# A change to a kernel

A Trainium2 kernel in raw Bass. Each change is traced through the code before it is run; then its result is given, and at the end why.

## The inputs

From the reference program:

~~~python
D_MODEL = 1024
BATCH = 1
SEQ = 1024
DEPTH = 1
HEAD_DIM = 64
N_Q_HEADS = D_MODEL // HEAD_DIM
N_KV_HEADS = 2
GQA_GROUP = N_Q_HEADS // N_KV_HEADS
WINDOW = 128
ATTN_WIDTH = N_Q_HEADS * HEAD_DIM
KV_WIDTH = N_KV_HEADS * HEAD_DIM
N_BUCKETS = 32
MAX_DISTANCE = 128
SGU_WIDTH = D_MODEL
SGU_GROUPS = 8
SGU_GROUP_DIM = SGU_WIDTH // SGU_GROUPS
CHUNK = 128
N_BRANCHES = 2
EPS = 1e-6
NEG_INF = -1e30
SPLITS = (ATTN_WIDTH, KV_WIDTH, KV_WIDTH, ATTN_WIDTH, SGU_WIDTH, SGU_WIDTH, SGU_WIDTH, D_MODEL, D_MODEL)
IN_COLS = 2 * ATTN_WIDTH + 2 * KV_WIDTH + 3 * SGU_WIDTH + N_BRANCHES * D_MODEL
kernel_name = "hybrid_swa_sink_gmlp_gated_block"
_drawn_inputs = setup_inputs
def setup_inputs(seed: int = 0) -> dict:
    key = jax.random.key(seed)
    ks = jax.random.split(key, 16)
    f32 = jnp.float32
    nrm = lambda k, shape, s: jax.random.normal(k, shape, f32) * s
    return {
        "x": nrm(ks[0], (BATCH, SEQ, D_MODEL), 1.0),
        "rel_bias": nrm(ks[1], (N_BUCKETS, N_Q_HEADS), 0.5),
        "pre_norm": 1.0 + nrm(ks[2], (DEPTH, D_MODEL), 0.05),
        "post_norm": 1.0 + nrm(ks[3], (DEPTH, D_MODEL), 0.05),
        "w_in": nrm(ks[4], (DEPTH, D_MODEL, IN_COLS), D_MODEL ** -0.5),
        "sinks": nrm(ks[5], (DEPTH, N_Q_HEADS), 0.5),
        "sgu_ln_g": 1.0 + nrm(ks[6], (DEPTH, SGU_WIDTH), 0.05),
        "sgu_ln_b": nrm(ks[7], (DEPTH, SGU_WIDTH), 0.02),
        "w_spatial": nrm(ks[8], (DEPTH, SGU_GROUPS, CHUNK, CHUNK), CHUNK ** -0.5),
        "b_spatial": 1.0 + nrm(ks[9], (DEPTH, SGU_GROUPS, CHUNK), 0.1),
        "w_branch_a": nrm(ks[10], (DEPTH, ATTN_WIDTH, D_MODEL), ATTN_WIDTH ** -0.5),
        "w_branch_b": nrm(ks[11], (DEPTH, SGU_WIDTH, D_MODEL), SGU_WIDTH ** -0.5),
        "w_out": nrm(ks[12], (DEPTH, D_MODEL, D_MODEL), D_MODEL ** -0.5),
    }
def setup_inputs(seed=0):
    import zlib
    import numpy as np
    out = dict(_drawn_inputs(seed))
    spreads = {}
    factors = {'sinks': 8.0, 'sgu_ln_g': 2.929, 'sgu_ln_b': 7.314}
    for name, (base, spread) in spreads.items():
        noise = np.random.default_rng([zlib.crc32(name.encode()), seed]).standard_normal(out[name].shape)
        drawn = base * np.exp(spread * noise) if base else spread * noise
        out[name] = __import__('jax').numpy.asarray(drawn.astype(out[name].dtype))
    for name, factor in factors.items():
        out[name] = (out[name] * factor).astype(out[name].dtype)
    return out
~~~

## The kernel

This version passes the check below. Parts that the changes do not touch are left out, as marked.

~~~python
import numpy as np
import concourse.bass as bass
from concourse import mybir
from contextlib import ExitStack
P = 128
D_MODEL = 1024
SEQ = 1024
HEAD_DIM = 64
N_HEADS = D_MODEL // HEAD_DIM
N_KV = 2
KT = D_MODEL // P
NT = SEQ // P
HALF = 512
N_BUCKETS = 32
MAX_DISTANCE = 128
WINDOW = 128
EPS = 1e-6
NEG_INF = -1e30
PAIRS = N_HEADS // 2
PAIRS_PER_KV = PAIRS // N_KV
Q_COL = 0
K_COL = Q_COL + D_MODEL
V_COL = K_COL + N_KV * HEAD_DIM
GA_COL = V_COL + N_KV * HEAD_DIM
U_COL = GA_COL + D_MODEL
VB_COL = U_COL + D_MODEL
GB_COL = VB_COL + D_MODEL
MGA_COL = GB_COL + D_MODEL
MGB_COL = MGA_COL + D_MODEL
N_U = NT
N_MB = N_U + 2 * KT
N_KVU = N_MB + 2 * KT
N_ATT = N_KVU + 2
N_YA = N_ATT + 3 * PAIRS
N_OUT = N_YA + KT
BIAS_ROW = 3 * P
# ... lines 37 to 44 left out
    def __init__(self, eng, sem):
        self.eng, self.sem, self.base, self.k = eng, sem, 0, 0
# ... lines 47 to 50 left out
    def at(self, base):
        self.base, self.k = base, 0
def build(nc, x, rel_bias, pre_norm, post_norm, w_in, sinks, sgu_ln_g, sgu_ln_b,
# ... lines 54 to 57 left out
    ACT = mybir.ActivationFunctionType
    ALU = mybir.AluOpType
# ... lines 60 to 63 left out
    mix_d = nc.dram_tensor("mix_d", [KT, P, SEQ], f32)
    acc_d = nc.dram_tensor("acc_d", [KT, P, SEQ], f32)
    sig_d = nc.dram_tensor("sig_d", [KT, P, SEQ], f32)
    bias_d = nc.dram_tensor("bias_d", [N_HEADS, BIAS_ROW], f32)
    skew_d = nc.dram_tensor("skew_d", [N_HEADS, P, BIAS_ROW], f32)
    with ExitStack() as ctx:
        def sb(name, shape, dt=f32, scope=ctx):
            return scope.enter_context(nc.sbuf_tensor(name, shape, dt))
        def sem(name):
            return ctx.enter_context(nc.semaphore(name))
        ht_hi = sb("ht_hi", [P, KT * SEQ], f32r)
        ht_lo = sb("ht_lo", [P, KT * SEQ], f32r)
        g_hi = sb("g_hi", [P, KT * SEQ], f32r)
        g_lo = sb("g_lo", [P, KT * SEQ], f32r)
        raw = [sb(f"raw{b}", [P, 1024]) for b in range(2)]
        w_hi = [sb(f"w_hi{b}", [P, 1024], f32r) for b in range(2)]
        w_lo = [sb(f"w_lo{b}", [P, 1024], f32r) for b in range(2)]
        buf_t = sb("buf_t", [P, SEQ])
        buf_a = sb("buf_a", [P, SEQ])
        buf_b = sb("buf_b", [P, SEQ])
        junk = sb("junk", [P, SEQ], bf16)
        ident = sb("ident", [P, P])
        neg_half = sb("neg_half", [P, 1])
        ssq = sb("ssq", [P, 2])
        msq = sb("msq", [P, 2])
        rstd = sb("rstd", [P, 2])
        bn6 = sb("bn6", [P, 12])
        mean_var = sb("mean_var", [P, 2])
# ... lines 92 to 106 left out
            pre_b = sb("pre_b", [P, D_MODEL], f32, s0)
# ... lines 108 to 113 left out
            ws_hi = sb("ws_hi", [P, KT * P], f32r, s0)
            ws_lo = sb("ws_lo", [P, KT * P], f32r, s0)
# ... lines 116 to 129 left out
        acc = [ctx.enter_context(nc.psum_tensor(f"acc{b}", [P, 1024], f32)) for b in range(2)]
        ps_t = ctx.enter_context(nc.psum_tensor("ps_t", [P, 1024], f32))
        ps_m = ctx.enter_context(nc.psum_tensor("ps_m", [P, 1024], f32))
        ps_s, ps_p = ps_t[:, 0:512], ps_t[:, 512:1024]
        raw_in = [sem(f"raw_in{b}") for b in range(2)]
        hi_done, lo_done = sem("hi_done"), sem("lo_done")
        unit_done = sem("unit_done")
        acc_free = [sem(f"acc_free{b}") for b in range(2)]
        x_in = [sem(f"x_in{b}") for b in range(2)]
        pre_in, ln_in, bs_in, wsp_in = sem("pre_in"), sem("ln_in"), sem("bs_in"), sem("wsp_in")
# ... lines 140 to 144 left out
        hs_hi, hs_lo = sem("hs_hi"), sem("hs_lo")
        ht_in = [sem(f"ht_in{b}") for b in range(2)]
        vb_in = [sem(f"vb_in{b}") for b in range(4)]
        wsh_ok, wsl_ok = sem("wsh_ok"), sem("wsl_ok")
        vg_ok, var_ok, lnr_ok, vn_ok = sem("vg_ok"), sem("var_ok"), sem("lnr_ok"), sem("vn_ok")
        vnh_ok, vnl_ok = sem("vnh_ok"), sem("vnl_ok")
        mix_done, mix_ok = sem("mix_done"), sem("mix_ok")
        mix_out = [sem(f"mix_out{b}") for b in range(2)]
        mix_in, gelu_ok, gate_t_ok, um_ok, prod_ok = sem("mix_in"), sem("gelu_ok"), sem("gate_t_ok"), sem("um_ok"), sem("prod_ok")
        ghi_ok, g_ready = sem("ghi_ok"), sem("g_ready")
# ... lines 155 to 166 left out
        post_in, xr_in = sem("post_in"), [sem(f"xr_in{b}") for b in range(2)]
        mt_hi, mt_lo = sem("mt_hi"), sem("mt_lo")
        osq_ok, oms_ok, ors_ok, y_ok = sem("osq_ok"), sem("oms_ok"), sem("ors_ok"), sem("y_ok")
        y_out = [sem(f"y_out{b}") for b in range(2)]
        dve_own, pool_own, waited = sem("dve_own"), sem("pool_own"), sem("waited")
        block = ctx.enter_context(nc.Block())
        def stand_alone(eng):
            eng.sem_inc(waited, 1)
        def tile(buf, i, n=SEQ):
            return buf[:, bass.ds(i * n, n)]
        def col3(buf, i):
            return buf[:, :].rearrange("p (k s) -> p k s", k=KT)[:, :, bass.ds(i * P, P)]
        def k3(buf):
            return buf[:, :].rearrange("p (k s) -> p k s", k=KT)
        land = (raw[0], raw[1], buf_t, buf_a)
        def half(c, i=0, s=0):
            return c // 2 + (s // 2) * i if s else c // 2
        @block.sync
        def _(sp):
            def load_raw(n, b, src, col):
                sp.wait_ge(hi_done, n - 1)
                stand_alone(sp)
                sp.wait_ge(lo_done, n - 1)
                stand_alone(sp)
                sp.dma_start(raw[b][:, :].rearrange("p (k c) -> p k c", c=P),
                             src[:, :, bass.ds(col, P)]).then_inc(raw_in[b], 16)
            def load_x(t, b):
                sp.dma_start(x_b[b][:, :], x[0, bass.ds(t * P, P), :]).then_inc(x_in[b], 16)
            def load_vb(k):
                if k >= 4:
                    sp.wait_ge(hi_done, k - 3)
                    sp.wait_ge(lo_done, k - 3)
                sp.dma_start(land[k % 4][:, :], w_in_t[:, k, VB_COL:VB_COL + D_MODEL]).then_inc(vb_in[k % 4], 16)
            def copy_h(t, b):
                sp.wait_ge(hs_lo, t + 1)
                stand_alone(sp)
                for src, dst in ((w_hi[b], ht_hi), (w_lo[b], ht_lo)):
                    sp.dma_start(col3(dst, t).bitcast(f32), k3(src).bitcast(f32)).then_inc(ht_in[b], 16)
            load_x(0, 0)
            load_vb(0)
            sp.dma_start(pre_b[:, :], pre_norm[0:1, :].to_broadcast([P, D_MODEL])).then_inc(pre_in, 16)
            load_vb(1)
            sp.dma_start(buf_b[:, :].rearrange("p (g s) -> p g s", g=KT),
                         w_spatial[0].rearrange("g t s -> t g s")).then_inc(wsp_in, 16)
# ... lines 211 to 225 left out
            def next_x(t, b):
                sp.wait_ge(tr_done, t)
                load_x(t, b)
                copy_h(t - 2, b)
            next_x(2, 0)
            next_x(3, 1)
            load_raw(N_U, 0, w_in_t, U_COL)
            load_raw(N_U + 1, 1, w_in_t, GB_COL)
            with sp.Fori(2, NT // 2) as i:
                for b in range(2):
# ... lines 236 to 286 left out
            for s in range(8):
                r, hf, kk = N_OUT + s, s // 4, s % 4
                sp.wait_ge(hi_done, r - 1)
                sp.wait_ge(lo_done, r - 1)
                sp.dma_start(raw[r % 2][:, :].rearrange("p (k c) -> p k c", k=2),
                             w_out_t[:, 2 * kk:2 * kk + 2, hf * HALF:(hf + 1) * HALF]).then_inc(raw_in[r % 2], 16)
            sp.wait_ge(acc_free[1], N_OUT // 2)
            sp.dma_start(buf_t[:, :], post_norm[0:1, :].to_broadcast([P, D_MODEL])).then_inc(post_in, 16)
            def load_res(t, b):
                sp.dma_start(x_r[b][:, :], x[0, bass.ds(t * P, P), :]).then_inc(xr_in[b], 16)
            def store(t, b):
                sp.wait_ge(y_ok, t + 1)
                sp.dma_start(out[0, bass.ds(t * P, P), :], (buf_a, buf_b)[b][:, :]).then_inc(y_out[b], 16)
            load_res(0, 0)
            load_res(1, 1)
            with sp.Fori(0, NT // 2 - 1) as i:
                for b in range(2):
                    store(2 * i + b, b)
                    load_res(2 * i + b + 2, b)
            store(NT - 2, 0)
            store(NT - 1, 1)
            for b in range(2):
                sp.wait_ge(y_out[b], 16 * NT // 2)
        @block.tensor
        def _(pe):
            def products(b, lh, ll, rh, rl):
                ops = []
                for k in range(KT):
# ... lines 315 to 320 left out
            def run(ops):
                last = None
                for o, l, r, a, z in ops:
                    last = nc.tensor.matmul(o, l, r, start=a, stop=z, skip_group_check=True)
                return last
            def start_unit(n, hn, b):
                pe.wait_ge(lo_done, n + 1)
                pe.wait_ge(acc_free[b], hn)
            def unit(n, hn, b, rh, rl):
                start_unit(n, hn, b)
                run(products(b, w_hi[b], w_lo[b], rh, rl)).then_inc(unit_done, 1)
            def transpose_h(t, b):
                pe.wait_ge(h_ok, t + 1)
                for k in range(KT):
                    last = nc.tensor.transpose(ps_t[:, k * P:(k + 1) * P], x_b[b][:, k * P:(k + 1) * P], ident[:, :])
                last.then_inc(tr_done, 1)
            def mix(t):
                pe.wait_ge(vnl_ok, t + 1)
                for g in range(KT):
                    c = slice(g * P, (g + 1) * P)
                    nc.tensor.matmul(ps_m[:, c], vn_hi[:, c], ws_hi[:, c], start=True, stop=False, skip_group_check=True)
                    nc.tensor.matmul(ps_m[:, c], vn_hi[:, c], ws_lo[:, c], start=False, stop=False, skip_group_check=True)
                    last = nc.tensor.matmul(ps_m[:, c], vn_lo[:, c], ws_hi[:, c], start=False, stop=True, skip_group_check=True)
                last.then_inc(mix_done, 1)
            def vb_unit(t, b, more=True):
                pe.wait_ge(hs_lo, t + 1)
                ops = products(b, w_hi[b], w_lo[b], g_hi, g_lo)
                if more:
                    run(ops[:20])
                    transpose_h(t + 1, 1 - b)
                    ops = ops[20:]
                run(ops).then_inc(unit_done, 1)
            pe.wait_ge(const_ok, 1)
            transpose_h(0, 0)
            pe.wait_ge(wsp_ok, 1)
            pe.wait_ge(hs_lo, 1)
            for g in range(KT):
                c = slice(g * P, (g + 1) * P)
                last = nc.tensor.transpose(ps_t[:, c], buf_b[:, c], ident[:, :])
            last.then_inc(tr_done, 1)
            ops = products(0, w_hi[0], w_lo[0], g_hi, g_lo)
            for k in range(KT):
                pe.wait_ge(lo_done, k + 1)
                last = run(ops[6 * k:6 * k + 6])
                if k == KT - 2:
                    pe.wait_ge(wsl_ok, 1)
                    transpose_h(1, 1)
            last.then_inc(unit_done, 1)
            with pe.Fori(0, NT // 2 - 1) as i:
                for b in (1, 0):
                    t = 2 * i + 2 - b
                    vb_unit(t, b)
                    mix(t - 1)
            vb_unit(NT - 1, 1, more=False)
            mix(NT - 2)
            for b in range(2):
                pe.wait_ge(ht_in[b], 16 * NT)
            unit(N_U, half(N_U), 0, ht_hi, ht_lo)
            mix(NT - 1)
            unit(N_U + 1, half(N_U), 1, ht_hi, ht_lo)
            with pe.Fori(1, KT) as g:
                for b in range(2):
                    unit(N_U + b + 2 * g, half(N_U, g, 2), b, ht_hi, ht_lo)
            with pe.Fori(0, KT) as j:
                unit(N_MB + 2 * j, half(N_MB, j, 2), 0, ht_hi, ht_lo)
                pe.wait_ge(g_ready, KT)
                unit(N_MB + 1 + 2 * j, half(N_MB, j, 2), 1, g_hi, g_lo)
            unit(N_KVU, half(N_KVU), 0, ht_hi, ht_lo)
# ... lines 389 to 395 left out
            def pair(kv, p, i, c, r, final=False):
# ... lines 397 to 436 left out
                def start_ya(j):
                    start_unit(N_YA + j, half(N_YA), j)
                    if j == 0:
                        pe.wait_ge(g_ready, 2 * KT - 1)
# ... lines 441 to 443 left out
                          (lambda: start_unit(n0 + 2, half(c + 2, i, 6), r), ops_m, True)]
                if final:
                    ya = [products(j, w_hi[j], w_lo[j], g_hi, g_lo) for j in range(2)]
                    beside += [(lambda: start_ya(0), ya[0][:-6], False), (lambda: start_ya(1), ya[1][:-6], False)]
                else:
                    beside.append((lambda: start_unit(n0 + 3, half(c + 3, i, 6), 1 - r), ops_a, True))
                at = [18 + 12 * k for k in range(11)]
                m = 0
                for start, ops, ends in beside:
                    start()
                    for n, op in enumerate(ops):
                        if m in at:
                            k = at.index(m)
# ... lines 457 to 463 left out
                        m += 1
                    if ends:
                        last.then_inc(unit_done, 1)
                if final:
                    pe.wait_ge(g_ready, 2 * KT)
                    for j in range(2):
                        run(ya[j][-6:]).then_inc(unit_done, 1)
            pe.wait_ge(klo_ok, 1)
            with pe.Fori(0, PAIRS_PER_KV // 2) as i:
                for r in range(2):
# ... lines 474 to 479 left out
            with pe.Fori(1, KT // 2) as i:
                for b in range(2):
                    unit(N_YA + b + 2 * i, half(N_YA, i, 2), b, g_hi, g_lo)
            def out_half(t, b, hf, first=False):
                rh, rl = ((wo_hi, wo_lo) if hf == 0 else (g_hi[:, 0:KT * HALF], g_hi[:, KT * HALF:2 * KT * HALF]))
                for k in range(KT):
                    if first and k % 2 == 0:
                        pe.wait_ge(lo_done, N_OUT + 4 * hf + k // 2 + 1)
                    if first and hf == 0 and k == KT - 1:
                        pe.wait_ge(mt_hi, 2)
                        pe.wait_ge(mt_lo, 2)
                    for l, r, kind in ((w_hi[b], rh, 0), (w_hi[b], rl, 1), (w_lo[b], rh, 2)):
                        last = nc.tensor.matmul(acc[b][:, hf * HALF:(hf + 1) * HALF], l[:, k * P:(k + 1) * P],
                                                r[:, k * HALF:(k + 1) * HALF], start=(k == 0 and kind == 0),
                                                stop=(k == KT - 1 and kind == 2), skip_group_check=True)
                return last
            def out_start(t, i, b):
                pe.wait_ge(mt_hi, t + 2)
                pe.wait_ge(mt_lo, t + 2)
                pe.wait_ge(acc_free[b], half(N_OUT, i, 2))
            pe.wait_ge(mt_hi, 1)
            pe.wait_ge(mt_lo, 1)
            pe.wait_ge(acc_free[0], half(N_OUT))
            out_half(0, 0, 0, True)
            out_start(1, 0, 1)
            out_half(1, 1, 0)
            out_half(0, 0, 1, True).then_inc(unit_done, 1)
            out_half(1, 1, 1).then_inc(unit_done, 1)
            with pe.Fori(1, NT // 2) as i:
                for b in range(2):
                    out_start(2 * i + b, i, b)
                    out_half(2 * i + b, b, 0)
                    out_half(2 * i + b, b, 1).then_inc(unit_done, 1)
        @block.scalar
        def _(act):
            def split_hi(n, hn, b, dst=None):
                act.wait_ge(raw_in[b], 16 * (hn + 1 - N_U // 2))
                act.wait_ge(unit_done, n - 1)
                nc.scalar.activation(w_hi[b][:, :] if dst is None else dst, raw[b][:, :], ACT.Copy).then_inc(hi_done, 1)
            def vb_hi(k):
                act.wait_ge(vb_in[k % 4], 16 * (k // 4 + 1))
                nc.scalar.activation(tile(g_hi, k), land[k % 4][:, :], ACT.Copy).then_inc(hi_done, 1)
            def square_x(t, ht, b):
                act.wait_ge(x_in[b], 16 * (ht + 1))
                nc.scalar.activation(junk[:, :], x_b[b][:, :], ACT.Square, accum_out=ssq[:, b:b + 1]).then_inc(ssq_ok, 1)
            def h_hi(t, n_tr, b):
                act.wait_ge(tr_done, n_tr)
                nc.scalar.activation(w_hi[b][:, :], ps_t[:, :], ACT.Copy).then_inc(hs_hi, 1)
            def gelu_v(t, b):
                act.wait_ge(unit_done, t + 1)
                nc.scalar.activation(buf_a[:, :], acc[b][:, :], ACT.Gelu).then_inc(acc_free[b], 1)
            def vn_split(t):
                act.wait_ge(vn_ok, t + 1)
                nc.scalar.activation(vn_hi[:, :], buf_a[:, :], ACT.Copy).then_inc(vnh_ok, 1)
            for b in range(2):
                act.sem_inc(mix_out[b], 16)
            act.sem_inc(spill_out, 16)
            square_x(0, 0, 0)
            vb_hi(0)
            h_hi(0, 1, 0)
            vb_hi(1)
            act.wait_ge(tr_done, 2)
            nc.scalar.activation(ws_hi[:, :], ps_t[:, :], ACT.Copy).then_inc(wsh_ok, 1)
            vb_hi(2)
            vb_hi(3)
            square_x(1, 0, 1)
            for k in range(4, KT):
                vb_hi(k)
            h_hi(1, 3, 1)
            act.wait_ge(lo_done, KT)
            gelu_v(0, 0)
            with act.Fori(0, NT // 2 - 1) as i:
                for b in (1, 0):
# ... lines 553 to 686 left out
            def split_out(s):
                r = N_OUT + s
                act.wait_ge(raw_in[r % 2], 16 * (r // 2 + 1 - N_U // 2))
                if s >= 4:
                    act.wait_ge(unit_done, N_OUT)
                nc.scalar.activation(tile(wo_hi if s < 4 else g_hi, s % 4), raw[r % 2][:, :], ACT.Copy).then_inc(hi_done, 1)
            def tile_hi(t, b, k0=0, k1=KT):
                act.wait_ge(unit_done, N_OUT + t - 1)
                nc.scalar.activation(w_hi[b][:, k0 * P:k1 * P].rearrange("p (k s) -> p k s", k=k1 - k0),
                                     ht_hi[:, :].bitcast(f32).rearrange("p (k s) -> p k s", k=KT)[:, k0:k1, bass.ds(t * P, P)],
                                     ACT.Copy).then_inc(mt_hi, 1)
# ... lines 698 to 703 left out
            split_out(3)
            act.wait_ge(mhi_ok, KT - 1)
            tile_hi(0, 0, 0, KT - 1)
            merged_hi(KT - 1)
            def square_out(t, b):
                if isinstance(t, int):
                    act.wait_ge(osq_ok, t)
                else:
                    act.wait_ge(mt_hi, t + 3)
                act.wait_ge(unit_done, N_OUT + t + 1)
                nc.scalar.activation(junk[:, :], acc[b][:, :], ACT.Square, accum_out=ssq[:, b:b + 1]).then_inc(osq_ok, 1)
            act.wait_ge(mhi_ok, KT)
            tile_hi(0, 0, KT - 1, KT)
            tile_hi(1, 1)
            for s in range(4, 8):
                split_out(s)
            with act.Fori(0, NT // 2 - 1) as i:
                for b in range(2):
                    square_out(2 * i + b, b)
                    tile_hi(2 * i + b + 2, b)
            square_out(NT - 2, 0)
            square_out(NT - 1, 1)
        @block.gpsimd
        def _(pool):
            def split_lo(n, b):
                pool.wait_ge(hi_done, n + 1)
                nc.gpsimd.tensor_tensor(w_lo[b][:, :], raw[b][:, :], w_hi[b][:, :].bitcast(f32), ALU.subtract).then_inc(lo_done, 1)
            def split_lo_to(n, b, dst, hi):
                pool.wait_ge(hi_done, n + 1)
# ... lines 733 to 747 left out
            rsqrt_h(0, 0)
            pool.wait_ge(wsp_in, 16)
            nc.gpsimd.affine_select(out=buf_b[:, :].rearrange("p (g s) -> p g s", g=KT),
                                    in_=buf_b[:, :].rearrange("p (g s) -> p g s", g=KT), compare_op=ALU.is_ge, fill=0.0,
                                    base=0, pattern=[[0, KT], [-1, P]], channel_multiplier=1).then_inc(wsp_ok, 1)
            rsqrt_h(1, 1)
            with pool.Fori(0, NT // 2 - 1) as i:
                for b in (1, 0):
                    t = 2 * i + 2 - b
                    rsqrt_h(t + 1, 1 - b)
# ... lines 758 to 811 left out
            def split_out(s):
                r = N_OUT + s
                if s < 4:
                    split_lo_to(r, r % 2, tile(wo_lo, s), tile(wo_hi, s))
                else:
                    split_lo_to(r, r % 2, tile(g_hi, s), tile(g_hi, s - 4))
            for s in range(4):
                split_out(s)
            def rsqrt_out(t, b):
                pool.wait_ge(oms_ok, t + 1)
                nc.gpsimd.tensor_tensor(rstd[:, b:b + 1], msq[:, b:b + 1], neg_half[:, :], ALU.pow).then_inc(ors_ok, 1)
            for s in range(4, 8):
                split_out(s)
            with pool.Fori(0, NT // 2) as i:
                for b in range(2):
                    rsqrt_out(2 * i + b, b)
        @block.vector
        def _(dve):
            own = Chain(dve, dve_own)
            def mean_sq(t, b):
                dve.wait_ge(ssq_ok, t + 1)
                nc.vector.tensor_scalar(msq[:, b:b + 1], ssq[:, b:b + 1], 1.0 / D_MODEL, EPS, ALU.mult, ALU.add).then_inc(msq_ok, 1)
            def norm_h(t, b):
                dve.wait_ge(rstd_ok, t + 1)
                nc.vector.scalar_tensor_tensor(out=x_b[b][:, :], in0=x_b[b][:, :], scalar=rstd[:, b:b + 1],
                                               in1=pre_b[:, :], op0=ALU.mult, op1=ALU.mult).then_inc(h_ok, 1)
            def h_lo(t, b):
                dve.wait_ge(hs_hi, t + 1)
                nc.vector.tensor_tensor(w_lo[b][:, :], ps_t[:, :], w_hi[b][:, :].bitcast(f32), ALU.subtract).then_inc(hs_lo, 1)
            def mix_read(t, ht, b):
                dve.wait_ge(mix_done, t + 1)
                dve.wait_ge(mix_out[b], 16 * (ht + 1))
                nc.vector.tensor_tensor(mix_b[b][:, :], ps_m[:, :], bs_b[:, :], ALU.add).then_inc(mix_ok, 1)
            def layer_norm(t, ht, b):
# ... lines 846 to 855 left out
                own.link(nc.vector.tensor_tensor(buf_a[:, :], buf_a[:, :], lng_b[:, :], ALU.mult))
                nc.vector.tensor_tensor(buf_a[:, :], buf_a[:, :], lnb_b[:, :], ALU.add).then_inc(vn_ok, 1)
            LN_LINKS = 4
            def vb_lo(k):
                dve.wait_ge(hi_done, k + 1)
                nc.vector.tensor_tensor(tile(g_lo, k), land[k % 4][:, :], tile(g_hi, k).bitcast(f32), ALU.subtract).then_inc(lo_done, 1)
            mean_sq(0, 0)
            dve.wait_ge(pre_in, 16)
            norm_h(0, 0)
            vb_lo(0)
            h_lo(0, 0)
            vb_lo(1)
            dve.wait_ge(wsh_ok, 1)
            nc.vector.tensor_tensor(ws_lo[:, :], ps_t[:, :], ws_hi[:, :].bitcast(f32), ALU.subtract).then_inc(wsl_ok, 1)
            vb_lo(2)
            vb_lo(3)
            mean_sq(1, 1)
            norm_h(1, 1)
            for k in range(4, KT):
                vb_lo(k)
            h_lo(1, 1)
            dve.wait_ge(ln_in, 32)
            dve.wait_ge(bs_in, 16)
            with dve.Fori(0, NT // 2 - 1) as i:
                own.at(2 * LN_LINKS * i)
                for b in (1, 0):
                    t = 2 * i + 2 - b
                    mean_sq(t + 1, 1 - b)
                    norm_h(t + 1, 1 - b)
                    layer_norm(t - 1, i, 1 - b)
                    h_lo(t + 1, 1 - b)
                    mix_read(t - 1, i, 1 - b)
            own.at(LN_LINKS * (NT - 2))
            layer_norm(NT - 2, NT // 2 - 1, 0)
            mix_read(NT - 2, NT // 2 - 1, 0)
            layer_norm(NT - 1, NT // 2 - 1, 1)
            mix_read(NT - 1, NT // 2 - 1, 1)
            with dve.Fori(0, KT) as g:
                dve.wait_ge(acc_free[0], half(N_U + 2, g, 2))
                dve.wait_ge(mix_in, 16 * (g + 1))
                nc.vector.tensor_tensor(buf_a[:, :], buf_a[:, :], buf_b[:, :], ALU.mult).then_inc(um_ok, 1)
                dve.wait_ge(gate_t_ok, g + 1)
                nc.vector.scalar_tensor_tensor(out=buf_t[:, :], in0=buf_t[:, :], scalar=1.0, in1=acc[1][:, :],
# ... lines 899 to 996 left out
            def tile_lo(t, b, k0=0, k1=KT):
                dve.wait_ge(unit_done, N_OUT + t - 1)
                nc.vector.tensor_copy(w_lo[b][:, k0 * P:k1 * P].rearrange("p (k s) -> p k s", k=k1 - k0),
                                      ht_lo[:, :].bitcast(f32).rearrange("p (k s) -> p k s", k=KT)[:, k0:k1, bass.ds(t * P, P)]
                                      ).then_inc(mt_lo, 1)
# ... lines 1002 to 1014 left out
            merge(KT - 2, KT // 2 - 1, 0)
            dve.wait_ge(g_ready, 3 * KT - 1)
            tile_lo(0, 0, 0, KT - 1)
            merge(KT - 1, KT // 2 - 1, 1)
            dve.wait_ge(g_ready, 3 * KT)
            tile_lo(0, 0, KT - 1, KT)
            tile_lo(1, 1)
            dve.wait_ge(post_in, 16)
            def out_tile(t, b, ht, first):
                y = (buf_a, buf_b)[b]
                dve.wait_ge(osq_ok, t + 1)
                nc.vector.tensor_scalar(msq[:, b:b + 1], ssq[:, b:b + 1], 1.0 / D_MODEL, EPS, ALU.mult, ALU.add).then_inc(oms_ok, 1)
                if not first:
                    dve.wait_ge(y_out[b], 16 * ht)
                dve.wait_ge(ors_ok, t + 1)
                nc.vector.scalar_tensor_tensor(out=y[:, :], in0=acc[b][:, :], scalar=rstd[:, b:b + 1], in1=buf_t[:, :],
                                               op0=ALU.mult, op1=ALU.mult).then_inc(acc_free[b], 1)
                dve.wait_ge(acc_free[b], N_OUT // 2 + 1 + ht)
                dve.wait_ge(xr_in[b], 16 * (ht + 1))
                nc.vector.tensor_tensor(y[:, :], y[:, :], x_r[b][:, :], ALU.add).then_inc(y_ok, 1)
            out_tile(0, 0, 0, True)
            tile_lo(2, 0)
            out_tile(1, 1, 0, True)
            tile_lo(3, 1)
            with dve.Fori(1, NT // 2 - 1) as i:
                for b in range(2):
                    out_tile(2 * i + b, b, i, False)
                    tile_lo(2 * i + b + 2, b)
            for b in range(2):
                out_tile(NT - 2 + b, b, NT // 2 - 1, False)
INPUTS = ("x", "rel_bias", "pre_norm", "post_norm", "w_in", "sinks", "sgu_ln_g", "sgu_ln_b", "w_spatial",
          "b_spatial", "w_branch_a", "w_branch_b", "w_out")
def kernel(**inputs):
# ... lines 1048 to 1051 left out
    for name in INPUTS:
        a = np.ascontiguousarray(inputs[name])
        arrays["in_" + name] = a
        args.append(nc.dram_tensor("in_" + name, a.shape, mybir.dt.from_np(a.dtype), kind="ExternalInput").ap())
    args.append(nc.dram_tensor("out", inputs["x"].shape, mybir.dt.float32, kind="ExternalOutput").ap())
# ... lines 1057 to 1060 left out
~~~

## The check

Each version is built for the chip and then run in the instruction-level simulator with its race detector on. The run must end, and the outputs must be finite and agree with the reference within bounds. A version can fail by a data race, a semaphore race, a deadlock, NaN or inf, wrong values, a read of memory that it has not written, or a refusal by the build. The simulator fills memory that was never written with NaN and refuses most reads of bytes that still belong to an earlier tile. The race detector takes semaphore waits and drains, with what follows from them, as order. Queue order serves between TensorE's matmuls and transposes, except in the row-tile case below; on another engine it does not order a compute instruction's write after an earlier compute instruction's read, whatever the distance. It also counts as data races, when nothing orders them, two engines on one PSUM bank and 32-partition quadrant, reads included; two matmuls from different row tiles of one tiling mode into one bank and quadrant; and two Pool instructions in which different Q7 cores both read or both write the same 16 partitions, the cores being counted from each operand's start partition. A wait on an engine's compute instruction covers its earlier compute instructions. Most reads of SBUF or PSUM bytes last written under another tensor's name are refused, padding included.

## Change 1, to the kernel above

~~~diff
--- before.py
+++ after.py
@@ -85,6 +85,7 @@
         ident = sb("ident", [P, P])
         neg_half = sb("neg_half", [P, 1])
         ssq = sb("ssq", [P, 2])
+        ssq_h = sb("ssq_h", [P, 2])
         msq = sb("msq", [P, 2])
         rstd = sb("rstd", [P, 2])
         bn6 = sb("bn6", [P, 12])
@@ -145,6 +146,7 @@
         hs_hi, hs_lo = sem("hs_hi"), sem("hs_lo")
         ht_in = [sem(f"ht_in{b}") for b in range(2)]
         vb_in = [sem(f"vb_in{b}") for b in range(4)]
+        vb_lo_dve, vb_lo_pool = sem("vb_lo_dve"), sem("vb_lo_pool")
         wsh_ok, wsl_ok = sem("wsh_ok"), sem("wsl_ok")
         vg_ok, var_ok, lnr_ok, vn_ok = sem("vg_ok"), sem("var_ok"), sem("lnr_ok"), sem("vn_ok")
         vnh_ok, vnl_ok = sem("vnh_ok"), sem("vnl_ok")
@@ -168,6 +170,7 @@
         mt_hi, mt_lo = sem("mt_hi"), sem("mt_lo")
         osq_ok, oms_ok, ors_ok, y_ok = sem("osq_ok"), sem("oms_ok"), sem("ors_ok"), sem("y_ok")
         y_out = [sem(f"y_out{b}") for b in range(2)]
+        wo_lo_dve, half_done, yw_ok, ssum_ok = sem("wo_lo_dve"), sem("half_done"), sem("yw_ok"), sem("ssum_ok")
         dve_own, pool_own, waited = sem("dve_own"), sem("pool_own"), sem("waited")
         block = ctx.enter_context(nc.Block())
         def stand_alone(eng):
@@ -179,6 +182,18 @@
         def k3(buf):
             return buf[:, :].rearrange("p (k s) -> p k s", k=KT)
         land = (raw[0], raw[1], buf_t, buf_a)
+        vb_by_pool = (2, 4, 6)
+        vb_by_dve = tuple(k for k in range(KT) if k not in vb_by_pool)
+        def wait_wo(eng, s):
+            if s in (5, 7):
+                eng.wait_ge(wo_lo_dve, 1 if s == 5 else 2)
+            else:
+                eng.wait_ge(lo_done, N_OUT + (s if s < 5 else 5) + 1)
+        def wait_vb_lo(eng, k):
+            if k in vb_by_pool:
+                eng.wait_ge(vb_lo_pool, vb_by_pool.index(k) + 1)
+            else:
+                eng.wait_ge(vb_lo_dve, vb_by_dve.index(k) + 1)
         def half(c, i=0, s=0):
             return c // 2 + (s // 2) * i if s else c // 2
         @block.sync
@@ -194,8 +209,7 @@
                 sp.dma_start(x_b[b][:, :], x[0, bass.ds(t * P, P), :]).then_inc(x_in[b], 16)
             def load_vb(k):
                 if k >= 4:
-                    sp.wait_ge(hi_done, k - 3)
-                    sp.wait_ge(lo_done, k - 3)
+                    wait_vb_lo(sp, k - 4)
                 sp.dma_start(land[k % 4][:, :], w_in_t[:, k, VB_COL:VB_COL + D_MODEL]).then_inc(vb_in[k % 4], 16)
             def copy_h(t, b):
                 sp.wait_ge(hs_lo, t + 1)
@@ -203,8 +217,8 @@
                 for src, dst in ((w_hi[b], ht_hi), (w_lo[b], ht_lo)):
                     sp.dma_start(col3(dst, t).bitcast(f32), k3(src).bitcast(f32)).then_inc(ht_in[b], 16)
             load_x(0, 0)
+            sp.dma_start(pre_b[:, :], pre_norm[0:1, :].to_broadcast([P, D_MODEL])).then_inc(pre_in, 16)
             load_vb(0)
-            sp.dma_start(pre_b[:, :], pre_norm[0:1, :].to_broadcast([P, D_MODEL])).then_inc(pre_in, 16)
             load_vb(1)
             sp.dma_start(buf_b[:, :].rearrange("p (g s) -> p g s", g=KT),
                          w_spatial[0].rearrange("g t s -> t g s")).then_inc(wsp_in, 16)
@@ -229,6 +243,8 @@
                 copy_h(t - 2, b)
             next_x(2, 0)
             next_x(3, 1)
+            wait_vb_lo(sp, 4)
+            wait_vb_lo(sp, 5)
             load_raw(N_U, 0, w_in_t, U_COL)
             load_raw(N_U + 1, 1, w_in_t, GB_COL)
             with sp.Fori(2, NT // 2) as i:
@@ -287,7 +303,10 @@
             for s in range(8):
                 r, hf, kk = N_OUT + s, s // 4, s % 4
                 sp.wait_ge(hi_done, r - 1)
-                sp.wait_ge(lo_done, r - 1)
+                if s < 2:
+                    sp.wait_ge(lo_done, r - 1)
+                else:
+                    wait_wo(sp, s - 2)
                 sp.dma_start(raw[r % 2][:, :].rearrange("p (k c) -> p k c", k=2),
                              w_out_t[:, 2 * kk:2 * kk + 2, hf * HALF:(hf + 1) * HALF]).then_inc(raw_in[r % 2], 16)
             sp.wait_ge(acc_free[1], N_OUT // 2)
@@ -297,6 +316,11 @@
             def store(t, b):
                 sp.wait_ge(y_ok, t + 1)
                 sp.dma_start(out[0, bass.ds(t * P, P), :], (buf_a, buf_b)[b][:, :]).then_inc(y_out[b], 16)
+            def store_last():
+                for hf in range(2):
+                    sp.wait_ge(y_ok, NT + hf)
+                    cols = slice(hf * HALF, (hf + 1) * HALF)
+                    sp.dma_start(out[0, SEQ - P:SEQ, cols], buf_b[:, cols]).then_inc(y_out[1], 16)
             load_res(0, 0)
             load_res(1, 1)
             with sp.Fori(0, NT // 2 - 1) as i:
@@ -304,9 +328,9 @@
                     store(2 * i + b, b)
                     load_res(2 * i + b + 2, b)
             store(NT - 2, 0)
-            store(NT - 1, 1)
-            for b in range(2):
-                sp.wait_ge(y_out[b], 16 * NT // 2)
+            store_last()
+            sp.wait_ge(y_out[0], 16 * NT // 2)
+            sp.wait_ge(y_out[1], 16 * (NT // 2 + 1))
         @block.tensor
         def _(pe):
             def products(b, lh, ll, rh, rl):
@@ -336,48 +360,56 @@
                 last.then_inc(tr_done, 1)
             def mix(t):
                 pe.wait_ge(vnl_ok, t + 1)
+                if not (isinstance(t, int) and t == 0):
+                    pe.wait_ge(mix_ok, t)
                 for g in range(KT):
                     c = slice(g * P, (g + 1) * P)
                     nc.tensor.matmul(ps_m[:, c], vn_hi[:, c], ws_hi[:, c], start=True, stop=False, skip_group_check=True)
                     nc.tensor.matmul(ps_m[:, c], vn_hi[:, c], ws_lo[:, c], start=False, stop=False, skip_group_check=True)
                     last = nc.tensor.matmul(ps_m[:, c], vn_lo[:, c], ws_hi[:, c], start=False, stop=True, skip_group_check=True)
                 last.then_inc(mix_done, 1)
-            def vb_unit(t, b, more=True):
+            def vb_unit(t, b, mixes=True, more=True):
                 pe.wait_ge(hs_lo, t + 1)
                 ops = products(b, w_hi[b], w_lo[b], g_hi, g_lo)
+                run(ops[:12])
+                if mixes:
+                    mix(t - 2)
+                run(ops[12:22])
                 if more:
-                    run(ops[:20])
                     transpose_h(t + 1, 1 - b)
-                    ops = ops[20:]
-                run(ops).then_inc(unit_done, 1)
+                run(ops[22:]).then_inc(unit_done, 1)
+            def unit_with_mix(n, b, t):
+                start_unit(n, half(n), b)
+                ops = products(b, w_hi[b], w_lo[b], ht_hi, ht_lo)
+                run(ops[:12])
+                mix(t)
+                run(ops[12:]).then_inc(unit_done, 1)
             pe.wait_ge(const_ok, 1)
             transpose_h(0, 0)
             pe.wait_ge(wsp_ok, 1)
-            pe.wait_ge(hs_lo, 1)
             for g in range(KT):
                 c = slice(g * P, (g + 1) * P)
-                last = nc.tensor.transpose(ps_t[:, c], buf_b[:, c], ident[:, :])
+                last = nc.tensor.transpose(ps_m[:, c], buf_b[:, c], ident[:, :])
             last.then_inc(tr_done, 1)
+            pe.wait_ge(hs_lo, 1)
             ops = products(0, w_hi[0], w_lo[0], g_hi, g_lo)
             for k in range(KT):
-                pe.wait_ge(lo_done, k + 1)
+                wait_vb_lo(pe, k)
                 last = run(ops[6 * k:6 * k + 6])
-                if k == KT - 2:
-                    pe.wait_ge(wsl_ok, 1)
+                if k == 2:
                     transpose_h(1, 1)
             last.then_inc(unit_done, 1)
-            with pe.Fori(0, NT // 2 - 1) as i:
+            pe.wait_ge(wsl_ok, 1)
+            vb_unit(1, 1, mixes=False)
+            vb_unit(2, 0)
+            with pe.Fori(1, NT // 2 - 1) as i:
                 for b in (1, 0):
-                    t = 2 * i + 2 - b
-                    vb_unit(t, b)
-                    mix(t - 1)
+                    vb_unit(2 * i + 2 - b, b)
             vb_unit(NT - 1, 1, more=False)
-            mix(NT - 2)
             for b in range(2):
                 pe.wait_ge(ht_in[b], 16 * NT)
-            unit(N_U, half(N_U), 0, ht_hi, ht_lo)
-            mix(NT - 1)
-            unit(N_U + 1, half(N_U), 1, ht_hi, ht_lo)
+            unit_with_mix(N_U, 0, NT - 2)
+            unit_with_mix(N_U + 1, 1, NT - 1)
             with pe.Fori(1, KT) as g:
                 for b in range(2):
                     unit(N_U + b + 2 * g, half(N_U, g, 2), b, ht_hi, ht_lo)
@@ -444,13 +476,15 @@
                           (lambda: start_unit(n0 + 2, half(c + 2, i, 6), r), ops_m, True)]
                 if final:
                     ya = [products(j, w_hi[j], w_lo[j], g_hi, g_lo) for j in range(2)]
-                    beside += [(lambda: start_ya(0), ya[0][:-6], False), (lambda: start_ya(1), ya[1][:-6], False)]
+                    beside += [(lambda: start_ya(0), ya[0][:-6], False), (lambda: start_ya(1), ya[1][:24], False),
+                               (lambda: pe.wait_ge(g_ready, 2 * KT), ya[0][-6:], True), (None, ya[1][24:], True)]
                 else:
                     beside.append((lambda: start_unit(n0 + 3, half(c + 3, i, 6), 1 - r), ops_a, True))
                 at = [18 + 12 * k for k in range(11)]
                 m = 0
                 for start, ops, ends in beside:
-                    start()
+                    if start:
+                        start()
                     for n, op in enumerate(ops):
                         if m in at:
                             k = at.index(m)
@@ -464,10 +498,6 @@
                         m += 1
                     if ends:
                         last.then_inc(unit_done, 1)
-                if final:
-                    pe.wait_ge(g_ready, 2 * KT)
-                    for j in range(2):
-                        run(ya[j][-6:]).then_inc(unit_done, 1)
             pe.wait_ge(klo_ok, 1)
             with pe.Fori(0, PAIRS_PER_KV // 2) as i:
                 for r in range(2):
@@ -480,36 +510,44 @@
             with pe.Fori(1, KT // 2) as i:
                 for b in range(2):
                     unit(N_YA + b + 2 * i, half(N_YA, i, 2), b, g_hi, g_lo)
-            def out_half(t, b, hf, first=False):
+            def out_half(t, b, hf, ks=range(KT), first=False):
                 rh, rl = ((wo_hi, wo_lo) if hf == 0 else (g_hi[:, 0:KT * HALF], g_hi[:, KT * HALF:2 * KT * HALF]))
-                for k in range(KT):
+                for k in ks:
                     if first and k % 2 == 0:
-                        pe.wait_ge(lo_done, N_OUT + 4 * hf + k // 2 + 1)
-                    if first and hf == 0 and k == KT - 1:
-                        pe.wait_ge(mt_hi, 2)
-                        pe.wait_ge(mt_lo, 2)
+                        wait_wo(pe, 4 * hf + k // 2)
                     for l, r, kind in ((w_hi[b], rh, 0), (w_hi[b], rl, 1), (w_lo[b], rh, 2)):
                         last = nc.tensor.matmul(acc[b][:, hf * HALF:(hf + 1) * HALF], l[:, k * P:(k + 1) * P],
                                                 r[:, k * HALF:(k + 1) * HALF], start=(k == 0 and kind == 0),
                                                 stop=(k == KT - 1 and kind == 2), skip_group_check=True)
                 return last
-            def out_start(t, i, b):
-                pe.wait_ge(mt_hi, t + 2)
-                pe.wait_ge(mt_lo, t + 2)
-                pe.wait_ge(acc_free[b], half(N_OUT, i, 2))
-            pe.wait_ge(mt_hi, 1)
-            pe.wait_ge(mt_lo, 1)
-            pe.wait_ge(acc_free[0], half(N_OUT))
-            out_half(0, 0, 0, True)
-            out_start(1, 0, 1)
-            out_half(1, 1, 0)
-            out_half(0, 0, 1, True).then_inc(unit_done, 1)
+            def out_start(n_copies, ht, b):
+                pe.wait_ge(mt_hi, n_copies)
+                pe.wait_ge(mt_lo, n_copies)
+                pe.wait_ge(acc_free[b], half(N_OUT, ht, 2))
+            out_start(1, 0, 0)
+            out_half(0, 0, 0, range(KT - 1), first=True)
+            out_start(2, 0, 1)
+            out_half(1, 1, 0, range(KT - 1))
+            for b in range(2):
+                pe.wait_ge(mt_hi, 3 + b)
+                pe.wait_ge(mt_lo, 3 + b)
+                out_half(b, b, 0, (KT - 1,))
+            out_half(0, 0, 1, first=True).then_inc(unit_done, 1)
             out_half(1, 1, 1).then_inc(unit_done, 1)
-            with pe.Fori(1, NT // 2) as i:
-                for b in range(2):
-                    out_start(2 * i + b, i, b)
+            with pe.Fori(1, NT // 2 - 1) as i:
+                for b in range(2):
+                    pe.wait_ge(osq_ok, 2 * i + b - 1)
+                    out_start(2 * i + b + 3, i, b)
                     out_half(2 * i + b, b, 0)
                     out_half(2 * i + b, b, 1).then_inc(unit_done, 1)
+            for b in range(2):
+                t = NT - 2 + b
+                pe.wait_ge(osq_ok, t - 1)
+                out_start(t + 3, NT // 2 - 1, b)
+                last = out_half(t, b, 0)
+                if b:
+                    last.then_inc(half_done, 1)
+                out_half(t, b, 1).then_inc(unit_done, 1)
         @block.scalar
         def _(act):
             def split_hi(n, hn, b, dst=None):
@@ -534,19 +572,20 @@
             for b in range(2):
                 act.sem_inc(mix_out[b], 16)
             act.sem_inc(spill_out, 16)
+            act.sem_inc(lo_done, N_U)
             square_x(0, 0, 0)
             vb_hi(0)
+            vb_hi(1)
+            vb_hi(2)
             h_hi(0, 1, 0)
-            vb_hi(1)
+            vb_hi(3)
             act.wait_ge(tr_done, 2)
-            nc.scalar.activation(ws_hi[:, :], ps_t[:, :], ACT.Copy).then_inc(wsh_ok, 1)
-            vb_hi(2)
-            vb_hi(3)
+            nc.scalar.activation(ws_hi[:, :], ps_m[:, :], ACT.Copy).then_inc(wsh_ok, 1)
             square_x(1, 0, 1)
             for k in range(4, KT):
                 vb_hi(k)
             h_hi(1, 3, 1)
-            act.wait_ge(lo_done, KT)
+            wait_vb_lo(act, KT - 1)
             gelu_v(0, 0)
             with act.Fori(0, NT // 2 - 1) as i:
                 for b in (1, 0):
@@ -704,25 +743,33 @@
             split_out(3)
             act.wait_ge(mhi_ok, KT - 1)
             tile_hi(0, 0, 0, KT - 1)
+            tile_hi(1, 1, 0, KT - 1)
             merged_hi(KT - 1)
-            def square_out(t, b):
-                if isinstance(t, int):
-                    act.wait_ge(osq_ok, t)
-                else:
-                    act.wait_ge(mt_hi, t + 3)
-                act.wait_ge(unit_done, N_OUT + t + 1)
-                nc.scalar.activation(junk[:, :], acc[b][:, :], ACT.Square, accum_out=ssq[:, b:b + 1]).then_inc(osq_ok, 1)
+            def square_out(t, b, cols=slice(0, D_MODEL), acc_to=None):
+                nc.scalar.activation(junk[:, cols], acc[b][:, cols], ACT.Square,
+                                     accum_out=ssq[:, b:b + 1] if acc_to is None else acc_to).then_inc(osq_ok, 1)
             act.wait_ge(mhi_ok, KT)
             tile_hi(0, 0, KT - 1, KT)
-            tile_hi(1, 1)
+            tile_hi(1, 1, KT - 1, KT)
             for s in range(4, 8):
                 split_out(s)
             with act.Fori(0, NT // 2 - 1) as i:
                 for b in range(2):
-                    square_out(2 * i + b, b)
-                    tile_hi(2 * i + b + 2, b)
+                    t = 2 * i + b
+                    act.wait_ge(mt_hi, t + 4)
+                    act.wait_ge(unit_done, N_OUT + t + 1)
+                    square_out(t, b)
+                    tile_hi(t + 2, b)
+            act.wait_ge(osq_ok, NT - 2)
+            act.wait_ge(unit_done, N_OUT + NT - 1)
             square_out(NT - 2, 0)
-            square_out(NT - 1, 1)
+            for hf in range(2):
+                act.wait_ge(osq_ok, NT - 1 + hf)
+                if hf == 0:
+                    act.wait_ge(half_done, 1)
+                else:
+                    act.wait_ge(unit_done, N_OUT + NT)
+                square_out(NT - 1, 1, slice(hf * HALF, (hf + 1) * HALF), ssq_h[:, hf:hf + 1])
         @block.gpsimd
         def _(pool):
             def split_lo(n, b):
@@ -750,7 +797,13 @@
             nc.gpsimd.affine_select(out=buf_b[:, :].rearrange("p (g s) -> p g s", g=KT),
                                     in_=buf_b[:, :].rearrange("p (g s) -> p g s", g=KT), compare_op=ALU.is_ge, fill=0.0,
                                     base=0, pattern=[[0, KT], [-1, P]], channel_multiplier=1).then_inc(wsp_ok, 1)
+            def vb_lo(k):
+                pool.wait_ge(hi_done, k + 1)
+                nc.gpsimd.tensor_tensor(tile(g_lo, k), land[k % 4][:, :], tile(g_hi, k).bitcast(f32), ALU.subtract).then_inc(vb_lo_pool, 1)
+            vb_lo(vb_by_pool[0])
             rsqrt_h(1, 1)
+            for k in vb_by_pool[1:]:
+                vb_lo(k)
             with pool.Fori(0, NT // 2 - 1) as i:
                 for b in (1, 0):
                     t = 2 * i + 2 - b
@@ -820,7 +873,7 @@
             def rsqrt_out(t, b):
                 pool.wait_ge(oms_ok, t + 1)
                 nc.gpsimd.tensor_tensor(rstd[:, b:b + 1], msq[:, b:b + 1], neg_half[:, :], ALU.pow).then_inc(ors_ok, 1)
-            for s in range(4, 8):
+            for s in (4, 6):
                 split_out(s)
             with pool.Fori(0, NT // 2) as i:
                 for b in range(2):
@@ -858,37 +911,41 @@
             LN_LINKS = 4
             def vb_lo(k):
                 dve.wait_ge(hi_done, k + 1)
-                nc.vector.tensor_tensor(tile(g_lo, k), land[k % 4][:, :], tile(g_hi, k).bitcast(f32), ALU.subtract).then_inc(lo_done, 1)
+                nc.vector.tensor_tensor(tile(g_lo, k), land[k % 4][:, :], tile(g_hi, k).bitcast(f32), ALU.subtract).then_inc(vb_lo_dve, 1)
+            def step(t, ht, b, mixes=True):
+                mean_sq(t + 1, 1 - b)
+                norm_h(t + 1, 1 - b)
+                layer_norm(t - 1, ht, 1 - b)
+                if mixes:
+                    mix_read(t - 2, ht - b, b)
+                h_lo(t + 1, 1 - b)
             mean_sq(0, 0)
             dve.wait_ge(pre_in, 16)
             norm_h(0, 0)
             vb_lo(0)
+            vb_lo(1)
             h_lo(0, 0)
-            vb_lo(1)
+            vb_lo(3)
             dve.wait_ge(wsh_ok, 1)
-            nc.vector.tensor_tensor(ws_lo[:, :], ps_t[:, :], ws_hi[:, :].bitcast(f32), ALU.subtract).then_inc(wsl_ok, 1)
-            vb_lo(2)
-            vb_lo(3)
+            nc.vector.tensor_tensor(ws_lo[:, :], ps_m[:, :], ws_hi[:, :].bitcast(f32), ALU.subtract).then_inc(wsl_ok, 1)
             mean_sq(1, 1)
             norm_h(1, 1)
-            for k in range(4, KT):
-                vb_lo(k)
+            vb_lo(5)
+            vb_lo(7)
             h_lo(1, 1)
             dve.wait_ge(ln_in, 32)
             dve.wait_ge(bs_in, 16)
-            with dve.Fori(0, NT // 2 - 1) as i:
+            step(1, 0, 1, mixes=False)
+            step(2, 0, 0)
+            with dve.Fori(1, NT // 2 - 1) as i:
                 own.at(2 * LN_LINKS * i)
                 for b in (1, 0):
-                    t = 2 * i + 2 - b
-                    mean_sq(t + 1, 1 - b)
-                    norm_h(t + 1, 1 - b)
-                    layer_norm(t - 1, i, 1 - b)
-                    h_lo(t + 1, 1 - b)
-                    mix_read(t - 1, i, 1 - b)
+                    step(2 * i + 2 - b, i, b)
             own.at(LN_LINKS * (NT - 2))
             layer_norm(NT - 2, NT // 2 - 1, 0)
+            mix_read(NT - 3, NT // 2 - 2, 1)
+            layer_norm(NT - 1, NT // 2 - 1, 1)
             mix_read(NT - 2, NT // 2 - 1, 0)
-            layer_norm(NT - 1, NT // 2 - 1, 1)
             mix_read(NT - 1, NT // 2 - 1, 1)
             with dve.Fori(0, KT) as g:
                 dve.wait_ge(acc_free[0], half(N_U + 2, g, 2))
@@ -1015,23 +1072,34 @@
             merge(KT - 2, KT // 2 - 1, 0)
             dve.wait_ge(g_ready, 3 * KT - 1)
             tile_lo(0, 0, 0, KT - 1)
+            tile_lo(1, 1, 0, KT - 1)
             merge(KT - 1, KT // 2 - 1, 1)
             dve.wait_ge(g_ready, 3 * KT)
-            tile_lo(0, 0, KT - 1, KT)
-            tile_lo(1, 1)
+            for b in range(2):
+                tile_lo(b, b, KT - 1, KT)
+            for s in (5, 7):
+                dve.wait_ge(hi_done, N_OUT + s + 1)
+                nc.vector.tensor_tensor(tile(g_hi, s), raw[1][:, :], tile(g_hi, s - 4).bitcast(f32), ALU.subtract).then_inc(wo_lo_dve, 1)
             dve.wait_ge(post_in, 16)
+            ys = (buf_a, buf_b)
+            def weigh(b, cols=slice(0, D_MODEL)):
+                return nc.vector.tensor_tensor(ys[b][:, cols], acc[b][:, cols], buf_t[:, cols], ALU.mult).then_inc(yw_ok, 1)
+            def mean_sq_out(b):
+                nc.vector.tensor_scalar(msq[:, b:b + 1], ssq[:, b:b + 1], 1.0 / D_MODEL, EPS, ALU.mult, ALU.add).then_inc(oms_ok, 1)
+            def norm_out(b, cols=slice(0, D_MODEL)):
+                nc.vector.scalar_tensor_tensor(out=ys[b][:, cols], in0=ys[b][:, cols], scalar=rstd[:, b:b + 1],
+                                               in1=x_r[b][:, cols], op0=ALU.mult, op1=ALU.add).then_inc(y_ok, 1)
             def out_tile(t, b, ht, first):
-                y = (buf_a, buf_b)[b]
-                dve.wait_ge(osq_ok, t + 1)
-                nc.vector.tensor_scalar(msq[:, b:b + 1], ssq[:, b:b + 1], 1.0 / D_MODEL, EPS, ALU.mult, ALU.add).then_inc(oms_ok, 1)
                 if not first:
                     dve.wait_ge(y_out[b], 16 * ht)
-                dve.wait_ge(ors_ok, t + 1)
-                nc.vector.scalar_tensor_tensor(out=y[:, :], in0=acc[b][:, :], scalar=rstd[:, b:b + 1], in1=buf_t[:, :],
-                                               op0=ALU.mult, op1=ALU.mult).then_inc(acc_free[b], 1)
+                dve.wait_ge(unit_done, N_OUT + t + 1)
+                nc.vector.tensor_tensor(ys[b][:, :], acc[b][:, :], buf_t[:, :], ALU.mult).then_inc(acc_free[b], 1)
+                dve.wait_ge(osq_ok, t + 1)
+                mean_sq_out(b)
                 dve.wait_ge(acc_free[b], N_OUT // 2 + 1 + ht)
                 dve.wait_ge(xr_in[b], 16 * (ht + 1))
-                nc.vector.tensor_tensor(y[:, :], y[:, :], x_r[b][:, :], ALU.add).then_inc(y_ok, 1)
+                dve.wait_ge(ors_ok, t + 1)
+                norm_out(b)
             out_tile(0, 0, 0, True)
             tile_lo(2, 0)
             out_tile(1, 1, 0, True)
@@ -1040,8 +1108,21 @@
                 for b in range(2):
                     out_tile(2 * i + b, b, i, False)
                     tile_lo(2 * i + b + 2, b)
-            for b in range(2):
-                out_tile(NT - 2 + b, b, NT // 2 - 1, False)
+            out_tile(NT - 2, 0, NT // 2 - 1, False)
+            dve.wait_ge(y_out[1], 16 * (NT // 2 - 1))
+            dve.wait_ge(half_done, 1)
+            weigh(1, slice(0, HALF))
+            dve.wait_ge(unit_done, N_OUT + NT)
+            weigh(1, slice(HALF, D_MODEL))
+            dve.wait_ge(osq_ok, NT + 1)
+            nc.vector.tensor_tensor(ssq[:, 1:2], ssq_h[:, 0:1], ssq_h[:, 1:2], ALU.add).then_inc(ssum_ok, 1)
+            dve.wait_ge(ssum_ok, 1)
+            mean_sq_out(1)
+            dve.wait_ge(yw_ok, 2)
+            dve.wait_ge(xr_in[1], 16 * NT // 2)
+            dve.wait_ge(ors_ok, NT)
+            for hf in range(2):
+                norm_out(1, slice(hf * HALF, (hf + 1) * HALF))
 INPUTS = ("x", "rel_bias", "pre_norm", "post_norm", "w_in", "sinks", "sgu_ln_g", "sgu_ln_b", "w_spatial",
           "b_spatial", "w_branch_a", "w_branch_b", "w_out")
 def kernel(**inputs):
~~~

### Trace

1. Hunks in order.
- New SBUF tensor `ssq_h` [P,2]; new semaphores `vb_lo_dve`, `vb_lo_pool`, `wo_lo_dve`, `half_done`, `yw_ok`, `ssum_ok`.
- Helpers `wait_wo`, `wait_vb_lo`; V-branch low parts k=2,4,6 go to Pool, k=0,1,3,5,7 to DVE.
- SP: `load_vb` waits through `wait_vb_lo`; `pre_b` load moved earlier; two waits before `load_raw(N_U...)`; `w_out` loads use `wait_wo`; last tile stored in halves.
- PE: `mix` waits `mix_ok` and runs two tiles late, inside units; the `w_spatial` transpose goes to `ps_m`; `transpose_h(1, 1)` moves to k==2; final pair reordered; output stage re-counted, with `osq_ok` waits and `half_done`.
- ACT: `sem_inc(lo_done, N_U)` at start; `ws_hi` from `ps_m`; `tile_hi` split; `square_out` loses its own waits; last tile squared in halves into `ssq_h`.
- Pool: own `vb_lo`; of s=4 to 7, `split_out` only for s=4,6.
- DVE: `step`; `ws_lo` from `ps_m`; low parts s=5,7; `out_tile` reordered; last tile in halves by `weigh`.

2. Constants: NT=8, KT=8, N_U=8, N_MB=24, N_KVU=40, N_ATT=42, N_YA=42+24=66, N_OUT=74. Left out: `products`, `layer_norm`, `link`, `merge`, `merged_hi`, `pair`, `rsqrt_h`, `vn_low`, `spill_mix` and the ACT loop at lines 553 to 686; nothing below rests on them.

3. V-branch landing buffers. `load_vb(4)` overwrites `land[0]` after `wait_vb_lo(sp, 0)`, that is `vb_lo_dve >= 1`. DVE `vb_lo(0)` waited `hi_done >= 1`, so ACT's read is covered as well and the dropped `hi_done` wait is not missed. k=5 needs `vb_lo_dve >= 2` (k=1), k=6 `vb_lo_pool >= 1` (k=2), k=7 `vb_lo_dve >= 3` (k=3). DVE runs 0,1,3,5,7 and Pool 2,4,6, matching the index tuples.

4. `lo_done` now stands at 8 from the start. Does `load_raw(8, 0)`, waiting `lo_done >= 7`, still protect `raw[0]`? Not by that wait; `wait_vb_lo(sp, 4)` (`vb_lo_pool >= 2`) covers `raw[0]` and `wait_vb_lo(sp, 5)` (`vb_lo_dve >= 4`) covers `raw[1]`. `gelu_v(0, 0)` writes `buf_a` = `land[3]` after `wait_vb_lo(act, 7)`, `vb_lo_dve >= 5`. Both close.

5. `ps_t` and `ps_m` early. `transpose_h(1, 1)` overwrites `ps_t`; PE has passed `pe.wait_ge(hs_lo, 1)`, and `h_lo(0)` waited `hs_hi >= 1`, so both readers are done. `ps_m`: PE writes, ACT reads after `tr_done >= 2`, DVE after `wsh_ok >= 1`, and `mix(0)` follows `pe.wait_ge(wsl_ok, 1)`. Cycle test: PE at k==2 needs `h_ok >= 2`; DVE `norm_h(1)` needs `wsh_ok` (`tr_done >= 2`, given before) and `rsqrt_h(1, 1)`, which follows Pool `vb_lo(2)` needing only `hi_done >= 3`. No cycle.

6. Mix order. PE: unit 2 holds mix(0), loop i=1 gives units 3,4 with mix 1,2, i=2 units 5,6 with mix 3,4, unit 7 mix 5, then mix 6 and 7 in `unit_with_mix`. DVE `step(2,0,0)` does `mix_read(0, 0, 0)`; `step(3,1,1)` does `mix_read(1, 0, 1)`; `step(6,2,0)` does `mix_read(4, 2, 0)`; tail (5,2,1), (6,3,0), (7,3,1). Slot and half-count equal t%2 and t//2 throughout. `mix(t)` waits `mix_ok >= t`, so `ps_m` is free. `vn_hi` is now read later; its rewrite guard sits in left-out lines.

7. `w_out` splits. Pool runs s=0..4 and 6, so `lo_done` reaches 75..79, then 80. `wait_wo`: s=4 gives 79, s=6 gives 74+5+1=80, s=5 and 7 give `wo_lo_dve` 1 and 2. r=79 and 81 are odd, so `raw[1]` is the right source. SP's load for s=7 waits `wait_wo(sp, 5)`, after DVE's read of `raw[1]`. The counts agree.

8. Copy counts. ACT: `tile_hi` (0, k0..6)=1, (1, k0..6)=2, (0, k7)=3, (1, k7)=4, tile t>=2 gives t+3. DVE `mt_lo` follows the same order. PE waits 1, 2, 3+b, then `2 * i + b + 3`; tile 7 needs 10. ACT's loop wait `mt_hi >= t + 4` is met by its own earlier copy: t=0 needs 4. Matching.

9. Rewrite of `acc[b]` for tile t. `acc_free[b]` now only covers DVE's read; does anything cover ACT's square of tile t-2? `pe.wait_ge(osq_ok, 2 * i + b - 1)`: t=2 needs 1, the square of tile 0; t=7 needs 6, tile 5. Closed.

10. Readers of `acc[b]` in `out_tile`. Before the change DVE read `acc[b]` after `osq_ok >= t + 1`, `oms_ok` and `ors_ok`, so after ACT's square. Now DVE has `dve.wait_ge(unit_done, N_OUT + t + 1)` followed by `tensor_tensor(ys[b][:, :], acc[b][:, :], buf_t[:, :], ALU.mult)`; `dve.wait_ge(osq_ok, t + 1)` stands after that read. ACT has `act.wait_ge(unit_done, N_OUT + t + 1)` followed by `activation(junk[:, cols], acc[b][:, cols], ACT.Square, ...)`. For t=0 both wait `unit_done >= 75` and both read all 1024 fp32 columns of `acc[0]`: two banks, all four quadrants.

11. Does another wait order the two reads at t=0? DVE's last earlier waits are `post_in` and `hi_done >= 82`, the latter from ACT's `split_out(7)`, which precedes `square_out(0, 0)` in ACT's stream and so says nothing of the square. ACT's last waits are `mt_hi >= 4` (its own), `raw_in` and `unit_done`. `unit_done >= 75` follows PE's waits on `mt_lo >= 4` and `wo_lo_dve >= 2`, both raised by DVE before its `acc[0]` read. Nothing puts either read after the other. The Trainium skill, page "PSUM — Partial Sum Buffer", states that two engines on one bank and quadrant at once raise a collision error, ScalarE read against VectorE read included, and the check counts that pair as a data race.

12. The same pattern repeats. t=3 (i=1, b=1): DVE waits `y_out[1] >= 16` and `unit_done >= 78`; `y_out` follows tile 1's store, which orders only the square of tile 1. Tile 7: ACT squares columns 0:512 of `acc[1]` after `half_done >= 1` and `osq_ok >= 7`, while `weigh(1, slice(0, HALF))` reads the same bank after `half_done >= 1`; the second halves meet the same way at `unit_done >= 82`. PE's write of columns 512:1024 is in the other bank, so that overlap is legal.

13. Tail counts. `osq_ok` reaches 9 = NT+1; both columns of `ssq_h` are written before the add; `ssum_ok` orders the DVE read-after-write. `y_ok` reaches 7, 8, 9 against SP waits 7, 8, 9; `y_out[1]` totals 3×16+2×16=80, as waited. All can be met.

14. Weighing. The early hunks close on printed lines, no cycle or miscount was found, and space grows by one [P,2] tensor. Left-out lines around `vn_hi` and `buf_b` leave some room for an earlier fault, unproven here. The unordered ACT and DVE reads of `acc[0]` at output tile 0 lack an ordering edge on every schedule. The forecast is a data race, a PSUM bank conflict between `square_out(0, 0)` and the multiply in `out_tile(0, 0, 0, True)`.

Verdict before the run: it fails with a data race (chance of passing: 4 in 100).

### Result

The version failed with a data race.

~~~text
PsumBankConflict: PSUM bank conflict (core 0): Activation READ(acc0) and the earlier DVE READ(acc0) both use PSUM bank 0, partitions 0-31, and nothing orders them: the earlier instruction is DVE instruction #851 and engine Activation is only synchronized with DVE instructions through #850.
Prior Instruction I-6087 : DVE TensorTensor wait:S[unit_done]>=75 out=[dt.float32@buf_a_set:[[1024, 128], [1, 1024]]] in=[dt.float32@acc0_set:[[1024, 128], [1, 1024]], dt.float32@buf_t_set:[[1024, 128], [1, 1024]]] op=AluOpType.mult  update:S[acc_free0]++1
Current Instruction I-4611 : ACT Activation wait:S[unit_done]>=R[Activation_tmp_4608] out=[dt.bfloat16@junk_set:[[1024, 128], [1, 1024]], dt.float32@ssq_set:[[2, 128], [1, 1]]] in=[dt.float32@acc0_set:[[1024, 128], [1, 1024]], 0, 1, 0] func=ActivationFunctionType.Square  update:S[osq_ok]++1
~~~

## Trying a fix

Step 10 of the trace found this fault. DVE instruction #851 (I-6087, `unit_done` >= 75) is the multiply of `out_tile`, and ACT's I-4611 is the first `square_out`, both reading bank 0 of `acc0`. Step 12's later tiles and two last halves have the same slip.

~~~diff
--- before.py
+++ after.py
@@ -1094,6 +1094,6 @@
                     dve.wait_ge(y_out[b], 16 * ht)
                 dve.wait_ge(unit_done, N_OUT + t + 1)
+                dve.wait_ge(osq_ok, t + 1)
                 nc.vector.tensor_tensor(ys[b][:, :], acc[b][:, :], buf_t[:, :], ALU.mult).then_inc(acc_free[b], 1)
-                dve.wait_ge(osq_ok, t + 1)
                 mean_sq_out(b)
                 dve.wait_ge(acc_free[b], N_OUT // 2 + 1 + ht)
@@ -1112,8 +1112,9 @@
             dve.wait_ge(y_out[1], 16 * (NT // 2 - 1))
             dve.wait_ge(half_done, 1)
+            dve.wait_ge(osq_ok, NT)
             weigh(1, slice(0, HALF))
             dve.wait_ge(unit_done, N_OUT + NT)
+            dve.wait_ge(osq_ok, NT + 1)
             weigh(1, slice(HALF, D_MODEL))
-            dve.wait_ge(osq_ok, NT + 1)
             nc.vector.tensor_tensor(ssq[:, 1:2], ssq_h[:, 0:1], ssq_h[:, 1:2], ALU.add).then_inc(ssum_ok, 1)
             dve.wait_ge(ssum_ok, 1)
~~~

Each multiply now follows the square of its columns: `osq_ok` t + 1 for whole tiles, 8 and 9 for the last halves. ACT's squares wait for PE and ACT only, and PE's tile t needs the square of t - 2, so no cycle appears. No space or increment changes. `ssq` is safe, since tile t + 2 needs a later `mt_lo`. A second race hidden in the output stage remains the main risk. Chance of passing: 90 in 100.

The patched version passed the check.

The run confirms that an `osq_ok` wait before each read of `acc[b]` is enough for the check; the patched version was not run on a chip. It cures the fault and gives up only the overlap of each square with the multiply of the same columns; the last tile's halves stay. Making ACT's square wait for VectorE's read instead would be another place. The run did not test the two hunks apart.

## Why change 1 failed

The rule is the one in the Trainium skill, "PSUM — Partial Sum Buffer": two engines may not use one bank and quadrant unordered, reads included. Before the change, `dve.wait_ge(osq_ok, t + 1)` stood before VectorE's read and protected it.

A chip would be harmed when the reads overlap: that page reports a collision error and mostly wrong data for colliding readers (not run here).

The trace in hindsight. Steps 10 and 11 decided it, and they hold: both reads wait on the same matmul count, and the `osq_ok` wait comes too late. The last tile's form of the fault, named in step 12, was not reached in the failing run; the patched version has both `weigh` calls behind `osq_ok` waits. Step 2 goes too far in saying that nothing below rests on the left-out parts: step 5 uses `rsqrt_h`, whose body is not printed. Step 6 left the rewrite guard of `vn_hi` to left-out lines, and step 14 kept that doubt and one on `buf_b` open. The patched version keeps those parts unchanged and passed, which settles both for the check.

To carry over. When a PSUM read is moved ahead of a wait so that ScalarE and VectorE both start from the matmul's completion semaphore, check whether the two read the same bank and quadrant. Any two engines' accesses there, reads included, need an order between them, from one semaphore or through a chain of waits.
